# A change to a kernel

A Trainium2 kernel in Tile for eight cores. Each change is traced through the code before it is run; then its result is given, and at the end why.

## The inputs

From the reference program:

~~~python
D_MODEL = 1024
BATCH = 1
SEQ = 512
DEPTH = 2
CHUNK = 64
Q_BLOCK = 128
CONV_K = 4
EPS = 1e-6
GLA_HEADS = 4
GLA_DK = 64
GLA_DV = 128
GLA_QK = GLA_HEADS * GLA_DK
GLA_WIDTH = GLA_HEADS * GLA_DV
GLA_GATE_RANK = 16
GLA_GATE_TEMP = 16.0
DIFF_HEADS = 4
DIFF_DH = 64
DIFF_DV = 2 * DIFF_DH
DIFF_QK = DIFF_HEADS * 2 * DIFF_DH
DIFF_WIDTH = DIFF_HEADS * DIFF_DV
MIX_WIDTH = GLA_WIDTH + DIFF_WIDTH
GLA_CONV_WIDTH = 2 * GLA_QK + GLA_WIDTH
SPLIT_SIZES = (GLA_QK, GLA_QK, GLA_WIDTH, GLA_GATE_RANK, GLA_WIDTH,
               DIFF_QK, DIFF_QK, DIFF_WIDTH, DIFF_WIDTH)
IN_WIDTH = 2 * GLA_QK + 2 * GLA_WIDTH + GLA_GATE_RANK + 2 * DIFF_QK + 2 * DIFF_WIDTH
DEPTH_2 = 1
CHUNK_2 = 128
A_WIDTH = D_MODEL
A_HEADS = 8
A_HEAD_DIM = A_WIDTH // A_HEADS
B_WIDTH = D_MODEL
B_GROUPS = 16
B_GROUP_DIM = B_WIDTH // B_GROUPS
CONV_WIDTH = 3
D_FF = ((8 * D_MODEL // 3 + 127) // 128) * 128
N_IN = 2 * A_WIDTH + 3 * B_WIDTH + 2 * D_MODEL
_drawn_inputs = setup_float32
def setup_float32(seed=0):
    out = dict(first_inputs(seed))
    for name, value in second_inputs(seed + 1).items():
        if name != "x":
            out[name + "_2"] = value
    return out
def setup_float32(seed=0):
    import zlib
    import numpy as np
    out = dict(_drawn_inputs(seed))
    spreads = {}
    factors = {'norm_g': 7.128,
     'w_gk': 3.165,
     'b_gk': 8.0,
     'gla_norm_g': 8.0,
     'qn_g': 8.0,
     'kn_g': 8.0,
     'lam_q1': 5.909,
     'lam_k1': 4.574,
     'lam_q2': 4.798,
     'lam_k2': 6.183,
     'diff_norm_g': 8.0,
     'sgu_norm_2': 200.0,
     'sgu_b_2': 200.0,
     'ffn2_norm_2': 83.912,
     'ffn1_norm_2': 8.0,
     'ffn1_w_in_2': 2.867,
     'ffn1_w_out_2': 2.875,
     'mix_norm_2': 5.925}
    for name, (base, spread) in spreads.items():
        noise = np.random.default_rng([zlib.crc32(name.encode()), seed]).standard_normal(out[name].shape)
        drawn = base * np.exp(spread * noise) if base else spread * noise
        out[name] = __import__('jax').numpy.asarray(drawn.astype(out[name].dtype))
    for name, factor in factors.items():
        out[name] = (out[name] * factor).astype(out[name].dtype)
    return out
def setup_inputs():
    return {k: jnp.asarray(v).astype(jnp.bfloat16) for k, v in setup_float32(0).items()}
~~~

## The kernel

This version passes the check below. Parts that the changes do not touch are left out, as marked.

~~~python
import math
import concourse.bass as bass
from concourse import mybir
from concourse.masks import make_identity
AF = mybir.ActivationFunctionType
ALU = mybir.AluOpType
AX = mybir.AxisListType
F32, BF, F16 = mybir.dt.float32, mybir.dt.bfloat16, mybir.dt.float16
G8 = [list(range(8))]
ALL = ("core_a", "core_b", "hbm")
T = 512
SC1 = 1.0 / 16.0
H = 256
GC = 0.044715
GS = 1.5957691216057308 * GC
SC2 = 1.0 / 256.0
EPS = 1e-6
LAM_INIT = [0.8 - 0.6 * math.exp(-0.3 * l) for l in range(2)]
def input_shard_spec():
    return {
        "norm_g": (None, ALL),
        "w_out": (None, None, ALL),
        "ffn1_norm_2": (None, ALL),
        "mix_norm_2": (None, ALL),
        "ffn2_norm_2": (None, ALL),
        "final_norm_2": (ALL,),
# ... lines 27 to 39 left out
    def __init__(self, slots, w=0.12, wp=0.12):
        self.free = {}
        self.w, self.wp = w, wp
        self.slots = {k: [0.0] * n for k, n in slots.items()}
        self.chains = []
        self.seq = 0
    def add(self, prio, gen, t=0.0):
# ... lines 47 to 99 left out
            self.free[eng] = end + (0.6 if eng == "X" else 0.0)
            for a in rel:
                self.slots[a].append(end + 0.2)
            self.step(c, end + 0.2)
def O(eng, dur, fn, acq=None, rel=None):
    return (eng, dur, fn, acq or "", rel or "")
def kernel(tc, ins, outs):
    nc = tc.nc
# ... lines 108 to 117 stand in the diff
    ):
        uid = [0]
        def sb(shape, dt=F32, tag=None, bufs=1):
            uid[0] += 1
            nm = f"{tag or 't'}_{uid[0]}"
            return pool.tile(shape, dt, name=nm, tag=tag or nm, bufs=bufs)
        def tmpf(tag, shape=(128, H), dt=F32, bufs=2):
            return sb(list(shape), dt, tag=tag, bufs=bufs)
        def psA(shape=(128, 512), dt=F32):
            uid[0] += 1
            return pp.tile(list(shape), dt, name=f"pa{uid[0]}", tag="A", bufs=5)
        def psB(shape=(128, 512), dt=F32):
            uid[0] += 1
            return pp.tile(list(shape), dt, name=f"pb{uid[0]}", tag="B", bufs=3)
        def hsl(h):
            return slice(H * h, H * h + H)
        GA = "R p f -> S p R f"
        GR = "R p f -> S (R p) f"
        A2A = "R p S f -> S p R f"
        def xchg(*items):
            with tc.collective(replica_groups=G8, shared_outs=[o for o, _, _ in items], sems=len(items)) as cc:
                incs = []
                for n, (o, i, kind) in enumerate(items):
                    kw = dict(rearrange=kind) if kind == A2A else dict(repeat=kind)
# ... lines 142 to 149 stand in the diff
                out=rowsA[3 * l : 3 * l + 3, :],
# ... lines 151 to 170 stand in the diff
        make_identity(nc, idb[:])
        id16 = sb([128, 128], F16)
        DVE.tensor_copy(id16[:], idb[:])
        ones_b = sb([128, 128], BF)
        DVE.memset(ones_b[:], 1.0)
        cst = sb([128, 4], F32)
        DVE.memset(cst[:, 0:1], EPS * SC1 * SC1)
# ... lines 178 to 183 stand in the diff
        POOL.memset(blk[:], 0.0)
        POOL.memset(blk[0:64, 0:64], 1.0)
        POOL.memset(blk[64:128, 64:128], 1.0)
        blkf = sb([128, 128], F32)
        POOL.tensor_copy(blkf[:], blk[:])
        scm = sb([128, H], F32)
        POOL.memset(scm[:], 1.0)
        POOL.memset(scm[:].rearrange("p (n c) -> p n c", c=64)[:, :, 0:1], 0.0)
        arow = sb([1, 128], BF)
        POOL.memset(arow[:], 0.0)
        POOL.memset(arow[:, 0:64], 1.0)
        nrow = sb([1, 64], BF)
        POOL.memset(nrow[:], -1e30)
        upad = [sb([128, T + 3], F16) for _ in range(2)]
        for u in upad:
            POOL.memset(u[:, 0:3], 0.0)
# ... lines 200 to 205 stand in the diff
        DVE.tensor_copy(colC0[:], pc0[:, 0:8])
        cc0 = sb([128, 8], F32)
        DVE.tensor_scalar(cc0[:], colC0[:], -44.0, None, op0=ALU.max)
        def sigm(dst, src, scale=-1.0):
            ACT.activation(dst, src, AF.Exp, scale=scale)
            ACT.activation(dst, dst, AF.Ln, bias=1.0)
            ACT.activation(dst, dst, AF.Exp, scale=-1.0)
# ... lines 213 to 217 left out
        DVE.tensor_tensor(cv[:, :, 1], cact[:], cv[:, :, 0], op=ALU.subtract)
        pA = psB([128, 16], BF)
        PE.transpose(pA[:, 0:8], rowsA[:], idb[0:8, 0:8])
# ... lines 221 to 224 left out
        sh16 = sb([128, 2], F16)
        adat = sb([128, 2], F32)
        def ada(l, j):
            pm = psB([128, 2])
            for k in range(8):
                PE.matmul(pm[:], wada[l][:, k, j, :], cv[:, k, :], start=(k == 0), stop=(k == 7))
            DVE.tensor_copy(adat[:], pm[:])
            DVE.scalar_tensor_tensor(
                mod[:, l, j : j + 1],
                adat[:, 0:1],
                adat[:, 1:2],
                colA[:, 3 * l + j : 3 * l + j + 1],
                op0=ALU.add,
                op1=ALU.add,
            )
            if j == 1:
                DVE.tensor_scalar(
                    gs[:, l : l + 1], mod[:, l, 1:2], 1.0, 1.0 if l == 0 else SC1, op0=ALU.add, op1=ALU.mult
                )
                DVE.tensor_tensor(gs[:, l : l + 1], gs[:, l : l + 1], colA[:, 6 + l : 7 + l], op=ALU.mult)
            if j == 0:
                DVE.tensor_copy(sh16[:, l : l + 1], mod[:, l, 0:1])
        ada(0, 1)
        gsall = sb([128, 8, 1], F32)
        shall = [sb([128, 8, 1], F16) for _ in range(2)]
        xchg((gsall[:], gs[:, 0:1], GA))
        win = [sb([128, 8, 512], BF, tag=f"W{i}") for i in range(2)]
        gate(win[0][0:1, 0, 0:1])
        def load_win(l):
            offs = [
                (0, 64, hd * 64 + isd * 1552 + hxd * 64),
                (64, 64, hd * 64 + isd * 1360 + hxd * 64 + 256),
                (128, 128, hd * 128 + isd * 1552 + 512),
                (256, 128, isd * 1552 + hxd * 128 + 1024),
                (384, 128, hd * 128 + isd * 2048 + 1040),
            ]
            for c0, n, off in offs:
                SP.dma_start(
                    out=win[l][:, :, c0 : c0 + n],
# ... lines 264 to 294 stand in the diff
        load_ada(1, 2)
        wo = [sb([128, 8, 128], BF) for _ in range(2)]
        def load_wo(l):
            SP.dma_start(out=wo[l][:], in_=ins["w_out"][l].rearrange("(k p) c -> p k c", p=128))
# ... lines 299 to 337 stand in the diff
        bias_ps = psB([128, 4])
        rB = None
        for t in range(4):
            cs = slice(128 * t, 128 * t + 128)
            p = psA()
            for k in range(8):
                PE.matmul(p[:], whi[:, k, cs], xall[:, k, :], start=(k == 0), stop=(k == 7 and t >= 2))
# ... lines 345 to 350 stand in the diff
                ln0 = sb([128, T], F32, tag="w5")
# ... lines 352 to 358 stand in the diff
                            bias_ps[:, u : u + 1],
                            win[0][:, k, 128 * u : 128 * u + 128],
                            shall[0][:, k, :],
                            start=(k == 0),
                            stop=(k == 7),
# ... lines 364 to 417 stand in the diff
            yield O("ACT", 0.52, lambda: ACT.activation(buf, buf, AF.Exp, scale=-1.0))
        def c_tail(ps_o, zt, zbias, zs, gcol, osc, og, evo, evz, evdone):
            yield evo
            sq = tmpf("sq", dt=BF)
            yield O("ACT", 0.3, lambda: ACT.activation(sq[:], ps_o, AF.Square, scale=osc))
            p = [None]
            def mm():
                p[0] = psB([128, H])
# ... lines 426 to 429 left out
            yield O("DVE", 0.4, lambda: DVE.scalar_tensor_tensor(zsg[:], zt, zbias, zs, op0=ALU.add, op1=ALU.mult))
            ln = tmpf("w1")
            yield O(
                "ACT",
                0.36,
                lambda: ACT.activation(ln[:], p[0][:], AF.Ln, scale=1.0 / 128.0, bias=cst[:, 2:3]),
# ... lines 436 to 438 left out
            yield O("ACT", 0.31, lambda: ACT.activation(ln[:], ln[:], AF.Exp, scale=-0.5))
# ... lines 440 to 444 left out
            t = yield O("DVE", 0.34, lambda: DVE.tensor_tensor(og, ps_o, zsg[:], op=ALU.mult))
            evdone.t = t
        Sst = sb([64, 8, 128], F32, tag="wlo")
        qT = [sb([128, T], F32, tag="dq0"), sb([128, T], F16, tag="dq1")]
        kT = [sb([128, T], F32, tag="dk0"), sb([128, T], F16, tag="dk1")]
        vTs = sb([128, 4, 128], F16, tag="dvT")
        zsA = sb([128, T], F32, tag="zs")
        qvA = sb([128, 2, T], F16, tag="gqv2")
        kvA = sb([128, 4, 192], F16, tag="gkv")
        avA = sb([128, 8], F32, tag="gav")
        prT = [sb([128, 4, 2, T], F16, tag="xtok") for _ in range(1)][0]
# ... lines 456 to 458 left out
        def gla_states(S, h, evkv, evo, po):
            yield evkv
            pu = []
            def um():
                for _ in range(2):
                    pu.append(psB([64, 2, 128]))
# ... lines 465 to 470 left out
            S16 = sb([64, 4, 128], F16, tag="gS16", bufs=2)
            evs = [Ev() for _ in range(4)]
            def rd(n):
                yield evs[n]
                g = 4 * h + n
                yield O("ACT", 0.2, lambda: ACT.activation(S16[:, n, :], Sst[:, g, :], AF.Copy))
# ... lines 477 to 502 left out
        def gla1(l, tmp, bias, og):
            S = Sched({"B": 2, "U": 1})
            evkd, evqv, evdf, evkv = Ev(), Ev(), Ev(), Ev()
            def g_gate():
                gl = sb([16, T], F16, tag="gl")
                yield O("DVE", 0.3, lambda: DVE.tensor_scalar(gl[:], tmp[2][0:16, :], bias[0:16, 2:3], None, op0=ALU.add))
                py = psA()
                yield O("PE", 0.3, lambda: PE.matmul(py[:], nwgk[:, l, :], gl[:], start=True, stop=True))
                y = sb([128, T], F32, tag="w2")
                yield O(
                    "DVE",
                    0.66,
                    lambda: DVE.tensor_scalar(y[:], py[:], nbgk[:, l : l + 1], 40.0, op0=ALU.add, op1=ALU.min),
                )
                yield O("ACT", 0.52, lambda: ACT.activation(y[:], y[:], AF.Exp))
                yield O("ACT", 0.52, lambda: ACT.activation(y[:], y[:], AF.Ln, bias=1.0))
                sp = sb([128, T], F32, tag="w3")
                yield O(
                    "DVE",
                    0.66,
                    lambda: DVE.scalar_tensor_tensor(
                        sp[:], py[:], nbgk[:, l : l + 1], y[:], op0=ALU.add, op1=ALU.max
                    ),
                )
                cs = sb([128, T], F32, tag="w4")
                for h in range(2):
                    yield O(
                        "DVE",
                        0.58,
                        lambda: DVE.tensor_tensor_scan(
                            cs[:, hsl(h)], scm[:], sp[:, hsl(h)], 0.0, op0=ALU.mult, op1=ALU.add
                        ),
                    )
                cs3 = cs[:].rearrange("p (n c) -> p n c", c=64)
                yield O(
                    "DVE",
                    0.6,
                    lambda: DVE.tensor_tensor(
                        df[64:128], cs3[64:128], cs3[64:128, :, 63:64].to_broadcast([64, 8, 64]), op=ALU.subtract
                    ),
                )
                evdf.t = yield O(
                    "ACT", 0.52, lambda: ACT.activation(df[64:128], df[64:128], AF.Exp, scale=1.0 / 16.0)
                )
                yield O(
                    "ACT", 0.1, lambda: ACT.activation(avA[0:64, :], cs3[0:64, :, 63], AF.Exp, scale=-1.0 / 16.0)
                )
            df = sb([128, 8, 64], F32, tag="w5")
            pqv = [psA() for _ in range(2)]
            sg = sb([128, 2, T], F32, tag="gsg")
            evc = [Ev(), Ev()]
            def g_conv(t):
                yield O(
                    "DVE",
                    0.4,
                    lambda: DVE.tensor_scalar(upad[t][:, 3 : 3 + T], tmp[t][:], bias[:, t : t + 1], None, op0=ALU.add),
# ... lines 559 to 565 left out
                yield O("DVE", 0.6, lambda: DVE.tensor_scalar(sg[:, t, :], pqv[t][:], -44.0, None, op0=ALU.max))
                yield from c_sigm(sg[:, t, :])
                evc[t].t = yield O(
                    "DVE", 0.6, lambda: DVE.tensor_tensor(qvA[:, t, :], pqv[t][:], sg[:, t, :], op=ALU.mult)
# ... lines 570 to 590 left out
                evkv.t = yield O("DVE", 0.45, lambda: DVE.tensor_copy(kvA[:], pT[0][:]), None, "B")
# ... lines 592 to 613 left out
        def gla2(l, tmp, bias, og):
            S = Sched({"B": 2, "U": 1})
# ... lines 616 to 629 left out
        def diff_one(i, m, n, evp, l):
# ... lines 631 to 643 left out
            evp.t = yield O(
                "ACT",
                0.25 + n / 1200.0,
                lambda: ACT.activation(
# ... lines 648 to 650 left out
                    bias=nmA[:, i, m : m + 1],
# ... lines 652 to 662 left out
                "DVE", 0.08, lambda: DVE.tensor_tensor(rc[:, 1:2], rc[:, 1:2], nlam[:, l : l + 1], op=ALU.mult)
# ... lines 664 to 698 left out
        def diff1(l, tmp, bias, og):
            S = Sched({"A": 4, "B": 2})
# ... lines 701 to 703 left out
            DVE.tensor_tensor(b2[:], bias[:, 0:1], gqk[:, l : l + 1], op=ALU.mult)
            evq = [Ev(), Ev()]
            evqk = Ev()
            def g_norm(t):
                sq = sb([128, T], sdt, tag=f"w{2+t}")
                yield O("ACT", 0.62, lambda: ACT.activation(sq[:], tmp[t][:], AF.Square, bias=bias[:, t : t + 1]))
                p = [None]
                def mm():
                    p[0] = psB()
# ... lines 713 to 715 left out
                yield O(
                    "ACT",
                    0.57,
                    lambda: ACT.activation(rr[:], p[0][:], AF.Ln, scale=1.0 / 64.0, bias=cst[:, 2:3]),
# ... lines 720 to 722 left out
                yield O("ACT", 0.52, lambda: ACT.activation(rr[:], rr[:], AF.Exp, scale=-0.5))
                if t == 0:
                    evq[0].t = yield O("DVE", 0.6, lambda: DVE.tensor_tensor(q[:], t2[:], rr[:], op=ALU.mult))
                else:
                    evq[1].t = yield O(
                        "DVE",
                        0.66,
                        lambda: DVE.scalar_tensor_tensor(
                            k[:], tmp[1][:], bias[:, 1:2], rr[:], op0=ALU.add, op1=ALU.mult
# ... lines 732 to 736 left out
            def g_q2():
                yield O(
                    "DVE",
                    0.45,
                    lambda: DVE.tensor_scalar(t2[:], tmp[0][:], gqk[:, l : l + 1], b2[:], op0=ALU.mult, op1=ALU.add),
                )
            def g_v():
                v16 = sb([128, T], F16, tag="gkd")
                yield O("DVE", 0.4, lambda: DVE.tensor_scalar(v16[:], tmp[2][:], bias[:, 2:3], None, op0=ALU.add))
                pT = [None]
                def tr():
                    pT[0] = psB([128, 4, 128], F16)
                    for c in range(4):
                        PE.transpose(pT[0][:, c, :], v16[:, 128 * c : 128 * c + 128], id16[:])
                yield O("PE", 0.4, tr, "B")
                yield O("DVE", 0.34, lambda: DVE.tensor_copy(vTs[:], pT[0][:]), None, "B")
            evz = Ev()
            def g_z():
                yield O(
                    "DVE",
                    0.4,
                    lambda: DVE.tensor_scalar(zsA[:], tmp[3][:], bias[:, 3:4], -44.0, op0=ALU.add, op1=ALU.max),
# ... lines 759 to 763 left out
            po = psB([128, H])
# ... lines 765 to 770 left out
            evp = [[Ev(), Ev()] for _ in range(4)]
# ... lines 772 to 777 left out
            S.add(
                1, c_tail(po[:], tmp[3][:, hs_], bias[:, 3:4], zsA[:, hs_], zg[:, l : l + 1], 1.0, og, evo, evz, evd)
            )
            S.run()
        def diff2(l, tmp, bias, og):
            S = Sched({"B": 2})
            z, evo, evd = Ev(), Ev(), Ev()
            z.t = 0.0
            po = psA([128, H])
# ... lines 787 to 790 left out
            S.add(
                3, c_tail(po[:], tmp[3][:, hs_], bias[:, 3:4], zsA[:, hs_], zg[:, l : l + 1], 1.0, og, evo, z, evd)
            )
            S.run()
        def arm(l, h, tmp, bias):
            og = sb([128, H], F16, tag="og", bufs=2)
            with tc.If(pid < 4) as cmp:
                (gla1, gla2)[h](l, tmp, bias, og[:])
            with cmp.Else():
                (diff1, diff2)[h](l, tmp, bias, og[:])
            return og
        def new_hs(dt=F16):
            return sb([128, 8, H], dt, tag="hs", bufs=5)
        fw1 = [sb([128, 8, 704], BF, tag=("Wf", "W1")[i]) for i in range(2)]
        fw2 = [sb([128, 3, 1024], BF, tag=("Va", "xall")[i]) for i in range(2)]
        wm = sb([128, 8, 7, 128], BF)
        wpr_t = sb([128, 3, 8, 128], BF, tag="whi")
        wpr = [wpr_t[:, i] for i in range(3)]
        def ffn_pieces(i):
            w = ins[f"ffn{i+1}_w_in_2"][0]
            w2 = ins[f"ffn{i+1}_w_out_2"][0]
            def p1(kh, gu):
                d = fw1[i][:, 4 * kh : 4 * kh + 4, 352 * gu : 352 * gu + 352]
                return d, lambda: SP.dma_start(
                    out=d,
                    in_=w[512 * kh : 512 * kh + 512, bass.ds(pid * 352 + 2816 * gu, 352)].rearrange(
                        "(k p) c -> p k c", p=128
                    ),
                )
            def p2(k):
                if k < 2:
                    return fw2[i][:, k, :], lambda: SP.dma_start(out=fw2[i][:, k, :], in_=w2[128 * k : 128 * k + 128, :])
                return fw2[i][0:96, 2, :], lambda: SP.dma_start(out=fw2[i][0:96, 2, :], in_=w2[256:352, :])
            return [p1(kh, gu) for kh in range(2) for gu in range(2)] + [p2(k) for k in range(3)]
        def load_wm(j):
            SP.dma_start(
# ... lines 827 to 832 stand in the diff
        ada(1, 2)
        pX = psB([128, 512], BF)
        for c in range(4):
            PE.transpose(pX[:, 128 * c : 128 * c + 128], xo[:, c, :], idb[:])
# ... lines 837 to 850 stand in the diff
        S = Sched({"A": 5, "B": 3, "X": 1})
        def c_send(h, x32, gcol, D, prio):
            xs = tmpf("xs", dt=F16)
            D["evx"], D["evs"] = Ev(), Ev()
            yield O("DVE", 0.26, lambda: DVE.tensor_scalar(xs[:], x32[:], gcol, None, op0=ALU.mult))
            sq = tmpf("sqx", dt=BF)
            r = sb([1, H], F32, tag="ssr", bufs=2)
            def ssq():
                p = [None]
                def mm():
                    p[0] = psB([1, H])
                    PE.matmul(p[0][:], ones_b[:, 0:1], sq[:], start=True, stop=True)
                yield O("PE", 0.15, mm, "B")
                yield O("DVE", 0.33, lambda: DVE.tensor_copy(r[:], p[0][:]), None, "B")
            yield O("ACT", 0.31, lambda: ACT.activation(sq[:], x32[:], AF.Square))
            yield from ssq()
            def ex():
                D["hs"] = new_hs()
                D["ss"] = sb([8, H], F32, tag="ssall", bufs=2)
                xchg((D["hs"][:], xs[:], GA), (D["ss"][:], r[:], GR))
            t = yield O("X", 2.6, ex)
            D["evx"].t = t
        def c_norm(D, sc, epscol):
# ... lines 874 to 876 left out
            def mm():
                p[0] = psB([128, H])
                PE.matmul(p[0][:], ones_f[0:8, :], D["ss"][:], start=True, stop=True)
# ... lines 880 to 882 left out
            yield O(
                "ACT",
                0.36,
                lambda: ACT.activation(
                    r[:], p[0][:], AF.Ln, scale=sc * sc / 1024.0, bias=cst[:, epscol : epscol + 1]
# ... lines 888 to 891 left out
            D["evr"].t = yield O("ACT", 0.31, lambda: ACT.activation(r[:], r[:], AF.Exp, scale=-0.5))
        def c_wout(l, h, oa, xold, gcol, X, D, sc, epscol, prio):
            p = [None]
            def mm():
                p[0] = psA([128, H])
# ... lines 897 to 912 left out
        for h, oa in ((0, oA), (1, oB)):
            S.add(h, c_wout(0, h, oa, xT0[:, hsl(h)], gs[:, 1:2], X, D1[h], SC1, 0, h), 3.0 * h)
        bias1 = sb([128, 4], F32, tag="bias", bufs=2)
        def c_bias():
            bp = [None]
            def mm():
                bp[0] = psB([128, 4])
                for u in range(4):
                    for k in range(8):
                        PE.matmul(
                            bp[0][:, u : u + 1],
                            win[1][:, k, 128 * u : 128 * u + 128],
                            shall[1][:, k, :],
# ... lines 926 to 929 left out
            yield O("DVE", 0.07, lambda: DVE.tensor_copy(bias1[:], bp[0][:]), None, "B")
        S.add(2, c_bias())
        tmp1 = [sb([128, T], F32, tag="mz", bufs=4) for _ in range(4)]
        def c_proj1(h):
            yield (D1[h], "evx")
            yield D1[h]["evx"]
            for t2 in range(2):
                p = [None]
                def mm():
                    p[0] = psA([128, 2, H])
                    for u in range(2):
                        t = 2 * t2 + u
                        for k in range(8):
                            PE.matmul(
                                p[0][:, u, :],
                                win[1][:, k, 128 * t : 128 * t + 128],
# ... lines 946 to 958 left out
                                tmp1[2 * t2 + u][:, hsl(h)], p[0][:, u, :], D1[h]["rb"][:], op=ALU.mult
                            ),
                            None,
                            "A" if u == 1 else None,
                        )
                S.add(3, ev(p, t2))
        S.add(2, c_proj1(0))
        S.add(2, c_proj1(1))
        S.run()
        gate(wm[0:1, 0, 2, 0:1])
        for j in (2, 4, 5, 6):
            load_wm(j)
        for i, nm in enumerate(["w_proj_a_2", "w_proj_b_2", "w_out_2"]):
            SP.dma_start(out=wpr[i], in_=ins[nm][0].rearrange("(k p) c -> p k c", p=128))
        ws_q = sb([128, 128], BF)
        SP.dma_start(out=ws_q[:], in_=ins["sgu_w_2"][0, 0])
        brow = sb([1, 128], BF)
        SP.dma_start(out=brow[:], in_=ins["sgu_b_2"][0])
        gsgu = sb([1, 128], BF)
        SP.dma_start(out=gsgu[:], in_=ins["sgu_norm_2"][0:1, bass.ds(pid * 128, 128)])
        cw2 = sb([3, 128], BF)
        SP.dma_start(out=cw2[:], in_=ins["conv_w_2"][0])
        ogA = arm(1, 0, tmp1, bias1)
        oA = new_hs()
        xchg((oA[:], ogA[:], GA))
        pW = psB([128, 128], BF)
        PE.transpose(pW[:], ws_q[:], idb[:])
        wsT = sb([128, 128], BF)
        DVE.tensor_copy(wsT[:], pW[:])
        pG = psB([128, 128])
# ... lines 989 to 991 left out
        pC2 = psB([128, 4], BF)
        PE.transpose(pC2[:, 0:3], cw2[:], idb[0:3, 0:3])
# ... lines 994 to 996 left out
        for j in range(3):
            DVE.tensor_scalar(diag2[:, j, :], idb[:], colC[:, j : j + 1], None, op0=ALU.mult)
# ... lines 999 to 1001 left out
        ogB = arm(1, 1, tmp1, bias1)
        oB = new_hs()
        xchg((oB[:], ogB[:], GA))
        S = Sched({"A": 5, "B": 3, "Z": 4, "W": 2}, 0.15, 0.75)
        sizes = [128, 128, 96]
        XN = [[None, None] for _ in range(4)]
        DN = [[dict(), dict()] for _ in range(4)]
        def wait_key(d, key):
            yield (d, key)
        def c_ffn(i, h, Xo, Xn, Din, after):
# ... lines 1012 to 1016 left out
            evh = [Ev() for _ in range(3)]
            def tailt(t, p):
# ... lines 1019 to 1022 left out
                gu1 = sb([128, 2, H], F32, tag="mz", bufs=4)
                yield O(
                    "DVE",
                    0.6,
                    lambda: DVE.tensor_tensor(
                        gu1[0:m], p[0][0:m], rb[0:m, :].unsqueeze(1).to_broadcast([m, 2, H]), op=ALU.mult
# ... lines 1029 to 1033 left out
                yield O("DVE", 0.2, lambda: DVE.tensor_scalar(c[0:m, :], gu1[0:m, 0, :], -44.0, None, op0=ALU.max))
# ... lines 1035 to 1043 left out
                for sc, bias_, fn in ((-1.0, None, AF.Exp), (1.0, 1.0, AF.Ln), (-1.0, None, AF.Exp)):
                    yield O(
                        "ACT",
                        0.31,
                        lambda: ACT.activation(c[0:m, :], c[0:m, :], fn, scale=sc, **({"bias": 1.0} if bias_ else {})),
# ... lines 1049 to 1051 left out
                    "DVE", 0.34, lambda: DVE.tensor_tensor(hid[0:m, t, :], w[0:m, :], c[0:m, :], op=ALU.mult), None, "ZW"
                )
            for t in range(3):
                m = sizes[t]
                p = [None]
                def mm():
                    p[0] = psA([128, 2, H])
                    for gu in range(2):
                        c0 = 352 * gu + 128 * t
                        for k in range(8):
                            PE.matmul(
                                p[0][0:m, gu, :],
                                fw1[i][:, k, c0 : c0 + m],
# ... lines 1065 to 1073 left out
            evp = [Ev() for _ in range(4)]
            def evac(s2, p):
                dst = part[:, 2 * s2 : 2 * s2 + 2, :]
                if s2 % 2:
                    evp[s2].t = yield O("ACT", 0.48, lambda: ACT.activation(dst, p[0][:], AF.Copy), None, "A")
                else:
                    evp[s2].t = yield O("DVE", 0.6, lambda: DVE.tensor_copy(dst, p[0][:]), None, "A")
            for s2 in range(4):
                p = [None]
                def mm():
                    p[0] = psA([128, 2, H])
# ... lines 1085 to 1100 left out
            yield O("X", 2.4, lambda: xchg((red[:], part[:], A2A)))
            p = [None]
            def idm():
                p[0] = psA([128, H])
                for s in range(8):
                    PE.matmul(p[0][:], idb[:], red[:, s, :], start=(s == 0), stop=(s == 7))
# ... lines 1107 to 1118 left out
            def f(h, xn):
                yield from c_send(h, xn, gcol, Dn[h], h)
                yield from c_norm(Dn[h], SC2, 1)
# ... lines 1122 to 1124 left out
            hids.append(sb([128, 2, 3, H], BF, tag="Vb"))
            ios.append((sb([128, 2, 8, H], BF, tag="xtok"), sb([128, 2, 8, H], BF, tag="hsq")))
# ... lines 1127 to 1151 left out
                    "DVE", 0.6, lambda: DVE.tensor_tensor(z[:], p[0][:], bc2(Din["rb"]), op=ALU.mult), "Z", "A"
# ... lines 1153 to 1160 left out
                yield O("DVE", 0.34, lambda: DVE.tensor_scalar(q[:], q[:], -44.0 / GS, None, op0=ALU.max))
# ... lines 1162 to 1165 left out
                yield O("DVE", 0.6, lambda: DVE.tensor_tensor(vu[:], z[:], q[:], op=ALU.mult), None, "Z")
# ... lines 1167 to 1173 left out
                yield O("DVE", 0.2, lambda: DVE.tensor_copy(vT[:], pv[0][:]), None, "B")
# ... lines 1175 to 1209 left out
                    "DVE", 0.34, lambda: DVE.tensor_tensor(ya[:], pm[0][:], vu[:, 1, :], op=ALU.mult), None, "B"
# ... lines 1211 to 1218 left out
                yield O("DVE", 0.34, lambda: DVE.tensor_tensor(c[:], p[0][:, 0, :], rb[:], op=ALU.mult), "W")
                yield O("DVE", 0.34, lambda: DVE.tensor_tensor(t[:], p[0][:, 1, :], rb[:], op=ALU.mult), None, "A")
# ... lines 1221 to 1233 left out
                    "DVE", 0.34, lambda: DVE.tensor_tensor(b[:], p[0][:, 0, :], Din["rb"][:], op=ALU.mult), None, "A"
# ... lines 1235 to 1241 left out
                    "DVE", 0.6, lambda: DVE.tensor_tensor(g[:], p[0][:], bc2(Din["rb"]), op=ALU.mult), None, "A"
                )
                yield O("DVE", 0.34, lambda: DVE.tensor_scalar(g[:], g[:], -44.0, None, op0=ALU.max))
# ... lines 1245 to 1269 left out
                "DVE", 0.34, lambda: DVE.tensor_tensor(yb[:], p[0][:], m_["b"][:], op=ALU.mult), None, "B"
# ... lines 1271 to 1289 left out
            yield O("DVE", 0.6, lambda: DVE.tensor_tensor(mm_[:], p[0][:], m_["g"][:], op=ALU.mult), "Z", "A")
            mg = tmpf("mgx", dt=BF)
            yield O("DVE", 0.34, lambda: DVE.tensor_tensor(mg[:], mm_[:, 0, :], mm_[:, 1, :], op=ALU.add), None, "Z")
# ... lines 1293 to 1303 left out
            yield O("DVE", 0.34, lambda: DVE.tensor_tensor(xn[:], p[0][:], XN[1][h][:], op=ALU.add), None, "A")
# ... lines 1305 to 1322 left out
            yield O("DVE", 0.2, lambda: DVE.tensor_scalar(gx[:], xf[:], colB[:, 37:38], None, op0=ALU.mult))
# ... lines 1324 to 1338 left out
            yield O("DVE", 0.2, lambda: DVE.tensor_copy(pay[:], p["f"][:]), None, "B")
            fp = sb([128, 2], F32, tag="ssv", bufs=2)
            yield O("DVE", 0.07, lambda: DVE.tensor_copy(fp[:], p["s"][:]), None, "B")
# ... lines 1342 to 1354 left out
            oo = sb([128, 2, 8, 128], BF, tag=("wlo", "gsg")[h])
            def st(c):
                def f():
                    r0 = 256 * h + 128 * c
                    src = p["fin"][:, :, 128 * c : 128 * c + 128]
                    if c == 0:
                        DVE.tensor_scalar(oo[:, c], src, s[:, c : c + 1], None, op0=ALU.mult)
                    else:
                        ACT.activation(oo[:, c], src, AF.Copy, scale=s[:, c : c + 1])
                    SP.dma_start(out=out[0, r0 : r0 + 128, :], in_=oo[:, c].rearrange("p r f -> p (r f)"))
# ... lines 1365 to 1370 left out
~~~

## The check

Each version is built for the chip and then run in the instruction-level simulator with its race detector on. The run must end, and the outputs must be finite and agree with the reference within bounds. A version can fail by a data race, a semaphore race, a deadlock, NaN or inf, wrong values, a read of memory that it has not written, or a refusal by the build. The simulator fills memory that was never written with NaN and refuses most reads of bytes that still belong to an earlier tile. Tile gives a tile its slot at its first write; tiles of one tag take their slots in the order in which the code first writes them, while other ready work may be reordered; a deadlock over slots is found when the kernel is built.

## Change 1, to the kernel above

~~~diff
--- before.py
+++ after.py
@@ -108,10 +108,6 @@
     out = outs[0]
     PE, ACT, DVE, POOL, SP = nc.tensor, nc.scalar, nc.vector, nc.gpsimd, nc.sync
     ET = mybir.EngineType
-    pid = nc.partition_id()
-    hd = pid % 4
-    isd = pid // 4
-    hxd = hd * isd
     SET_LE = "natural_log_exp_and_others"
     with tc.sbuf_pool(name="sb", bufs=1) as pool, tc.psum_pool(name="ps", bufs=1) as pp, tc.manual_schedule(
         engines={ET.Activation, ET.SP, ET.PE, ET.DVE, ET.Pool}
@@ -142,8 +138,28 @@
                     incs.append(cc.remote_dma_broadcast_einops(o, i, remote_sem=cc.sems[n], **kw))
                 for n, (o, _, _) in enumerate(items):
                     cc.wait_inc(cc.sems[n], incs[n], acquire=[o])
+        x_tok = sb([128, 4, 1024], BF, tag="xtok")
+        def load_x(c):
+            SP.dma_start(
+                out=x_tok[:, 2 * c : 2 * c + 2, :],
+                in_=ins["x"][0, 256 * c : 256 * c + 256, :].rearrange("(c p) d -> p c d", p=128),
+            )
         rowsC = sb([8, 128], BF)
         SP.dma_start(out=rowsC[:], in_=ins["c"][0].rearrange("(k p) -> k p", p=128))
+        load_x(0)
+        pid = nc.partition_id()
+        hd = pid % 4
+        isd = pid // 4
+        hxd = hd * isd
+        wada = [sb([128, 8, 3, 128], BF, tag=("Va", "Vb")[i]) for i in range(2)]
+        def load_ada(l, j):
+            SP.dma_start(
+                out=wada[l][:, :, j, :],
+                in_=ins["w_ada"][l, :, bass.ds(pid * 128 + 1024 * j, 128)].rearrange("(k p) c -> p k c", p=128),
+            )
+        load_ada(0, 1)
+        load_x(1)
+        load_ada(0, 0)
         rowsA = sb([8, 128], BF)
         for l in range(2):
             ACT.dma_start(
@@ -151,20 +167,6 @@
                 in_=ins["b_ada"][l].rearrange("(j c) -> j c", j=3)[:, bass.ds(pid * 128, 128)],
             )
         ACT.dma_start(out=rowsA[6:8, :], in_=ins["norm_g"][:, :])
-        wada = [sb([128, 8, 3, 128], BF, tag=("Va", "Vb")[i]) for i in range(2)]
-        def load_ada(l, j):
-            SP.dma_start(
-                out=wada[l][:, :, j, :],
-                in_=ins["w_ada"][l, :, bass.ds(pid * 128 + 1024 * j, 128)].rearrange("(k p) c -> p k c", p=128),
-            )
-        load_ada(0, 1)
-        x_tok = sb([128, 4, 1024], BF, tag="xtok")
-        for c in range(2):
-            SP.dma_start(
-                out=x_tok[:, 2 * c : 2 * c + 2, :],
-                in_=ins["x"][0, 256 * c : 256 * c + 256, :].rearrange("(c p) d -> p c d", p=128),
-            )
-        load_ada(0, 0)
         def gate(t):
             DVE.memset(t, 0.0)
         idb = sb([128, 128], BF)
@@ -178,6 +180,8 @@
         DVE.memset(cst[:, 1:2], EPS * SC2 * SC2)
         DVE.memset(cst[:, 2:3], EPS)
         ACT.preload_act_table_set(SET_LE)
+        warm = sb([128, 8, 1], F32)
+        xchg((warm[:], cst[:, 0:1], GA))
         ones_f = sb([64, 128], F32)
         POOL.memset(ones_f[:], 1.0)
         blk = sb([128, 128], BF)
@@ -200,6 +204,32 @@
         NB = 40
         rowsB = sb([NB, 128], BF)
         POOL.memset(rowsB[:], 0.0)
+        for half in range(2):
+            cs = slice(64 * half, 64 * half + 64)
+            SP.dma_start(out=rowsB[20:22, cs], in_=ins["qn_g"][:, :])
+            SP.dma_start(out=rowsB[22:24, cs], in_=ins["kn_g"][:, :])
+        SP.dma_start(out=rowsB[16:18, :], in_=ins["gla_norm_g"][:, :])
+        SP.dma_start(out=rowsB[18:20, :], in_=ins["diff_norm_g"][:, :])
+        for i, nm in enumerate(["lam_q1", "lam_k1", "lam_q2", "lam_k2"]):
+            SP.dma_start(out=rowsB[26 + 2 * i : 28 + 2 * i, 0:64], in_=ins[nm][:, :])
+        cw = ins["conv_w"]
+        wgk = sb([16, 2, 128], BF)
+        def load_wgk():
+            for l in range(2):
+                SP.dma_start(
+                    out=rowsB[8 * l : 8 * l + 4, :].rearrange("j (h c) -> j h c", h=2),
+                    in_=cw[l, :, 0:512].rearrange("j (h c) -> j h c", h=2)[:, :, bass.ds(hd * 64, 64)],
+                )
+                SP.dma_start(out=rowsB[8 * l + 4 : 8 * l + 8, :], in_=cw[l, :, bass.ds(hd * 128 + 512, 128)])
+            for half in range(2):
+                cs = slice(64 * half, 64 * half + 64)
+                SP.dma_start(out=rowsB[24:26, cs], in_=ins["b_gk"][:, bass.ds(hd * 64, 64)])
+                SP.dma_start(
+                    out=wgk[:, :, cs], in_=ins["w_gk"][:, :, bass.ds(hd * 64, 64)].rearrange("l r c -> r l c")
+                )
+            for i, nm in enumerate(["ffn1_norm_2", "mix_norm_2", "ffn2_norm_2"]):
+                SP.dma_start(out=rowsB[34 + i : 35 + i, :], in_=ins[nm][:, :])
+            SP.dma_start(out=rowsB[37:38, :], in_=ins["final_norm_2"][:].unsqueeze(0))
         pc0 = psB([128, 16], BF)
         PE.transpose(pc0[:, 0:8], rowsC[:], idb[0:8, 0:8])
         colC0 = sb([128, 8], F32)
@@ -264,31 +294,7 @@
                     in_=ins["w_in"][l, :, bass.ds(off, n)].rearrange("(k p) c -> p k c", p=128),
                 )
         load_win(0)
-        xo = sb([128, 4, 128], BF)
-        SP.dma_start(out=xo[:], in_=ins["x"][0, :, bass.ds(pid * 128, 128)].rearrange("(c p) d -> p c d", p=128))
-        cw = ins["conv_w"]
-        for l in range(2):
-            SP.dma_start(out=rowsB[8 * l : 8 * l + 4, 0:64], in_=cw[l, :, bass.ds(hd * 64, 64)])
-            SP.dma_start(out=rowsB[8 * l : 8 * l + 4, 64:128], in_=cw[l, :, bass.ds(hd * 64 + 256, 64)])
-            SP.dma_start(out=rowsB[8 * l + 4 : 8 * l + 8, :], in_=cw[l, :, bass.ds(hd * 128 + 512, 128)])
-        SP.dma_start(out=rowsB[16:18, :], in_=ins["gla_norm_g"][:, :])
-        SP.dma_start(out=rowsB[18:20, :], in_=ins["diff_norm_g"][:, :])
-        for half in range(2):
-            cs = slice(64 * half, 64 * half + 64)
-            SP.dma_start(out=rowsB[20:22, cs], in_=ins["qn_g"][:, :])
-            SP.dma_start(out=rowsB[22:24, cs], in_=ins["kn_g"][:, :])
-            SP.dma_start(out=rowsB[24:26, cs], in_=ins["b_gk"][:, bass.ds(hd * 64, 64)])
-        for i, nm in enumerate(["lam_q1", "lam_k1", "lam_q2", "lam_k2"]):
-            SP.dma_start(out=rowsB[26 + 2 * i : 28 + 2 * i, 0:64], in_=ins[nm][:, :])
-        for i, nm in enumerate(["ffn1_norm_2", "mix_norm_2", "ffn2_norm_2"]):
-            SP.dma_start(out=rowsB[34 + i : 35 + i, :], in_=ins[nm][:, :])
-        SP.dma_start(out=rowsB[37:38, :], in_=ins["final_norm_2"][:].unsqueeze(0))
-        wgk = sb([16, 2, 128], BF)
-        for l in range(2):
-            for half in range(2):
-                SP.dma_start(
-                    out=wgk[:, l, 64 * half : 64 * half + 64], in_=ins["w_gk"][l, :, bass.ds(hd * 64, 64)]
-                )
+        load_wgk()
         load_ada(0, 2)
         load_ada(1, 1)
         load_ada(1, 0)
@@ -299,39 +305,99 @@
         load_wo(0)
         load_win(1)
         load_wo(1)
+        xo = sb([128, 4, 128], BF)
+        SP.dma_start(out=xo[:], in_=ins["x"][0, :, bass.ds(pid * 128, 128)].rearrange("(c p) d -> p c d", p=128))
         xall = sb([128, 8, T], BF, tag="xall")
-        for k in range(8):
-            pX = psA([128, 512], BF)
-            for c in range(4):
-                PE.transpose(
-                    pX[:, 128 * c : 128 * c + 128], x_tok[:, c, 128 * k : 128 * k + 128], idb[:]
-                )
-            if k % 2:
-                ACT.activation(xall[:, k, :], pX[:], AF.Copy)
-            else:
-                DVE.tensor_copy(xall[:, k, :], pX[:])
         sqx = sb([128, 8, T], BF, tag="hsq")
-        for k in range(8):
-            if k % 2:
-                ACT.activation(sqx[:, k, :], xall[:, k, :], AF.Square)
-            else:
-                POOL.tensor_tensor(sqx[:, k, :], xall[:, k, :], xall[:, k, :], op=ALU.mult)
-        ada(0, 0)
-        xchg((shall[0][:], sh16[:, 0:1], GA))
+        for g in range(2):
+            for k2 in range(4):
+                pX = psA([128, 2, H], BF)
+                for u in range(2):
+                    k = 2 * k2 + u
+                    for c in range(2):
+                        PE.transpose(
+                            pX[:, u, 128 * c : 128 * c + 128], x_tok[:, 2 * g + c, 128 * k : 128 * k + 128], idb[:]
+                        )
+                dst = xall[:, 2 * k2 : 2 * k2 + 2, H * g : H * g + H]
+                if k2 % 2:
+                    ACT.activation(dst, pX[:], AF.Copy)
+                else:
+                    DVE.tensor_copy(dst, pX[:])
+                sdst = sqx[:, 2 * k2 : 2 * k2 + 2, H * g : H * g + H]
+                if k2 % 2:
+                    ACT.activation(sdst, dst, AF.Square)
+                else:
+                    POOL.tensor_tensor(sdst, dst, dst, op=ALU.mult)
+        colB = sb([128, NB], F32)
+        diag = sb([128, 2, 8, 128], F16)
+        lamp = sb([64, 4], F32)
+        nwgk = sb([16, 2, 128], BF)
+        nbgk = sb([128, 2], F32)
+        gqk = sb([128, 2], F32)
+        zg = sb([128, 2], F32)
+        gcol8 = sb([128, 2], F32)
+        lexp = sb([128, 4], F32)
+        nlam = sb([128, 2], F32)
+        g2 = sb([128, 4], F32)
+        def params():
+            pC = psB([128, NB], BF)
+            PE.transpose(pC[:], rowsB[:], idb[0:NB, 0:NB])
+            DVE.tensor_copy(colB[:], pC[:])
+            for l in range(2):
+                for j in range(8):
+                    if l == 0:
+                        DVE.tensor_scalar(diag[:, l, j, :], id16[:], colB[:, j : j + 1], None, op0=ALU.mult)
+                    else:
+                        ACT.activation(diag[:, l, j, :], id16[:], AF.Copy, scale=colB[:, 8 + j : 9 + j])
+            for l in range(2):
+                for q in range(2):
+                    a = 26 + 4 * q + l
+                    DVE.tensor_tensor(
+                        lamp[:, 2 * l + q : 2 * l + q + 1], colB[0:64, a : a + 1], colB[0:64, a + 2 : a + 3], op=ALU.mult
+                    )
+            DVE.tensor_scalar(nwgk[:], wgk[:], -1.0, None, op0=ALU.mult)
+            DVE.tensor_scalar(nbgk[:], colB[:, 24:26], -1.0, None, op0=ALU.mult)
+            DVE.tensor_scalar(gcol8[:], colB[:, 16:18], 0.125, None, op0=ALU.mult)
+            for l in range(2):
+                DVE.tensor_scalar(zg[:, l : l + 1], colB[:, 18 + l : 19 + l], 1.0 - LAM_INIT[l], None, op0=ALU.mult)
+                DVE.scalar_tensor_tensor(
+                    gqk[:, l : l + 1],
+                    colB[:, 20 + l : 21 + l],
+                    0.125,
+                    colB[:, 22 + l : 23 + l],
+                    op0=ALU.mult,
+                    op1=ALU.mult,
+                )
+            pL = psB([128, 4])
+            PE.matmul(pL[:], ones_f[0:64, :], lamp[:], start=True, stop=True)
+            ACT.activation(lexp[:], pL[:], AF.Exp)
+            for l in range(2):
+                DVE.tensor_tensor(
+                    nlam[:, l : l + 1], lexp[:, 2 * l + 1 : 2 * l + 2], lexp[:, 2 * l : 2 * l + 1], op=ALU.subtract
+                )
+                DVE.tensor_scalar(nlam[:, l : l + 1], nlam[:, l : l + 1], -LAM_INIT[l], None, op0=ALU.add)
+            DVE.tensor_scalar(g2[:], colB[:, 34:38], SC2, None, op0=ALU.mult)
         whi = sb([128, 8, 512], F16, tag="whi")
         wlo = sb([128, 8, 256], F16, tag="wlo")
-        for t in range(4):
+        def scale_hi(t):
             cs = slice(128 * t, 128 * t + 128)
             for k in range(8):
                 if t == 2:
                     ACT.activation(whi[:, k, cs], win[0][:, k, cs], AF.Copy, scale=gsall[:, k, :])
                 else:
-                    DVE.tensor_scalar(whi[:, k, cs], win[0][:, k, cs], gsall[:, k, :], None, op0=ALU.mult)
+                    (POOL if t == 3 else DVE).tensor_scalar(
+                        whi[:, k, cs], win[0][:, k, cs], gsall[:, k, :], 1.0, op0=ALU.mult, op1=ALU.mult
+                    )
+        def scale_lo(t):
+            cs = slice(128 * t, 128 * t + 128)
+            for k in range(8):
+                DVE.scalar_tensor_tensor(
+                    wlo[:, k, cs], win[0][:, k, cs], gsall[:, k, :], whi[:, k, cs], op0=ALU.mult, op1=ALU.subtract
+                )
+        for t in range(4):
+            scale_hi(t)
             if t < 2:
-                for k in range(8):
-                    DVE.scalar_tensor_tensor(
-                        wlo[:, k, cs], win[0][:, k, cs], gsall[:, k, :], whi[:, k, cs], op0=ALU.mult, op1=ALU.subtract
-                    )
+                scale_lo(t)
         pss0 = psB()
         tmp = [sb([128, T], F32, tag="mz", bufs=4) for _ in range(4)]
         bias = sb([128, 4], F32, tag="bias", bufs=2)
@@ -345,6 +411,10 @@
             if t < 2:
                 for k in range(8):
                     PE.matmul(p[:], wlo[:, k, cs], xall[:, k, :], start=False, stop=(k == 7))
+            if t == 1:
+                ada(0, 0)
+                xchg((shall[0][:], sh16[:, 0:1], GA))
+                params()
             if t == 0:
                 for k in range(8):
                     PE.matmul(pss0[:], ones_b[:], sqx[:, k, :], start=(k == 0), stop=(k == 7))
@@ -352,7 +422,7 @@
                 ACT.activation(ln0[:], pss0[:], AF.Ln, scale=1.0 / 1024.0, bias=cst[:, 2:3])
                 rB = sb([128, T], F32, tag="rB0")
                 ACT.activation(rB[:], ln0[:], AF.Exp, scale=-0.5)
-            if t == 2:
+            if t == 3:
                 for u in range(4):
                     for k in range(8):
                         PE.matmul(
@@ -364,54 +434,6 @@
                         )
                 DVE.tensor_copy(bias[:], bias_ps[:])
             DVE.tensor_tensor(tmp[t][:], p[:], rB[:], op=ALU.mult)
-        pC = psB([128, NB], BF)
-        PE.transpose(pC[:], rowsB[:], idb[0:NB, 0:NB])
-        colB = sb([128, NB], F32)
-        DVE.tensor_copy(colB[:], pC[:])
-        diag = sb([128, 2, 8, 128], F16)
-        for l in range(2):
-            for j in range(8):
-                if l == 0:
-                    DVE.tensor_scalar(diag[:, l, j, :], id16[:], colB[:, j : j + 1], None, op0=ALU.mult)
-                else:
-                    ACT.activation(diag[:, l, j, :], id16[:], AF.Copy, scale=colB[:, 8 + j : 9 + j])
-        lamp = sb([64, 4], F32)
-        for l in range(2):
-            for q in range(2):
-                a = 26 + 4 * q + l
-                DVE.tensor_tensor(
-                    lamp[:, 2 * l + q : 2 * l + q + 1], colB[0:64, a : a + 1], colB[0:64, a + 2 : a + 3], op=ALU.mult
-                )
-        nwgk = sb([16, 2, 128], BF)
-        DVE.tensor_scalar(nwgk[:], wgk[:], -1.0, None, op0=ALU.mult)
-        nbgk = sb([128, 2], F32)
-        DVE.tensor_scalar(nbgk[:], colB[:, 24:26], -1.0, None, op0=ALU.mult)
-        gqk = sb([128, 2], F32)
-        zg = sb([128, 2], F32)
-        gcol8 = sb([128, 2], F32)
-        DVE.tensor_scalar(gcol8[:], colB[:, 16:18], 0.125, None, op0=ALU.mult)
-        for l in range(2):
-            DVE.tensor_scalar(zg[:, l : l + 1], colB[:, 18 + l : 19 + l], 1.0 - LAM_INIT[l], None, op0=ALU.mult)
-            DVE.scalar_tensor_tensor(
-                gqk[:, l : l + 1],
-                colB[:, 20 + l : 21 + l],
-                0.125,
-                colB[:, 22 + l : 23 + l],
-                op0=ALU.mult,
-                op1=ALU.mult,
-            )
-        pL = psB([128, 4])
-        PE.matmul(pL[:], ones_f[0:64, :], lamp[:], start=True, stop=True)
-        lexp = sb([128, 4], F32)
-        ACT.activation(lexp[:], pL[:], AF.Exp)
-        nlam = sb([128, 2], F32)
-        for l in range(2):
-            DVE.tensor_tensor(
-                nlam[:, l : l + 1], lexp[:, 2 * l + 1 : 2 * l + 2], lexp[:, 2 * l : 2 * l + 1], op=ALU.subtract
-            )
-            DVE.tensor_scalar(nlam[:, l : l + 1], nlam[:, l : l + 1], -LAM_INIT[l], None, op0=ALU.add)
-        g2 = sb([128, 4], F32)
-        DVE.tensor_scalar(g2[:], colB[:, 34:38], SC2, None, op0=ALU.mult)
         def c_sigm(buf, prio=0):
             yield O("ACT", 0.52, lambda: ACT.activation(buf, buf, AF.Exp, scale=-1.0))
             yield O("ACT", 0.52, lambda: ACT.activation(buf, buf, AF.Ln, bias=1.0))
@@ -827,6 +849,16 @@
                 out=wm[:, :, j, :],
                 in_=ins["w_in_2"][0, :, bass.ds(pid * 128 + 1024 * j, 128)].rearrange("(k p) c -> p k c", p=128),
             )
+        gate(fw1[0][0:1, 0, 0:1])
+        for _, f in ffn_pieces(0)[:4]:
+            f()
+        for j in (1, 0, 3):
+            load_wm(j)
+        for _, f in ffn_pieces(0)[4:]:
+            f()
+        ogA = arm(0, 0, tmp, bias)
+        oA = new_hs()
+        xchg((oA[:], ogA[:], GA))
         ada(0, 2)
         ada(1, 1)
         ada(1, 0)
@@ -837,14 +869,6 @@
         xT0 = sb([128, T], F32, tag="xT0")
         DVE.tensor_copy(xT0[:], pX[:])
         xchg((shall[1][:], sh16[:, 1:2], GA))
-        gate(fw1[0][0:1, 0, 0:1])
-        for _, f in ffn_pieces(0):
-            f()
-        for j in (1, 0, 3):
-            load_wm(j)
-        ogA = arm(0, 0, tmp, bias)
-        oA = new_hs()
-        xchg((oA[:], ogA[:], GA))
         ogB = arm(0, 1, tmp, bias)
         oB = new_hs()
         xchg((oB[:], ogB[:], GA))
~~~

### Trace

1. Hunks in order.
 - Hunk 1 removes `pid`, `hd`, `isd`, `hxd` from the top.
 - Hunk 2 adds `x_tok` (tag `xtok`) and `load_x` early, redefines `pid` and the rest after `load_x(0)`, and moves `wada` (tags `Va`, `Vb`) with its first loads.
 - Hunk 3 drops the old `wada`/`x_tok` block.
 - Hunk 4 adds `warm` [128,8,1] F32 and one `xchg` of `cst[:, 0:1]`.
 - Hunk 5 moves the `rowsB` loads up and puts the pid-dependent ones with `wgk` into `load_wgk()`.
 - Hunk 6 replaces the old parameter loads by `load_wgk()` and removes `xo` there.
 - Hunk 7 puts `xo` later, splits the `xall`/`sqx` loop into two halves, adds `params()`, and moves the t=3 scaling to POOL.
 - Hunks 8 and 9 call `ada(0, 0)`, the `shall[0]` exchange and `params()` at t=1, and the bias matmuls at t=3.
 - Hunk 10 removes the old parameter block.
 - Hunks 11 and 12 move the ffn loads, the wm loads and `arm(0, 0)` ahead of `ada(0, 2)`, `ada(1, 1)`, `ada(1, 0)`. Tags: `Wf`, `Va`.

2. Does anything read `pid` before its new line? `load_x(0)` and the `rowsC` load use constant slices. `rowsA`, `load_ada`, `load_wgk` and `load_win` run after the assignment. `arm` is called much later. The lines before the new assignment that are printed do not use it. Closed by `pid = nc.partition_id()` standing before `load_ada(0, 1)`.

3. `x_tok`: `load_x(0)` writes [:, 0:2, :] from rows 0..255, and `load_x(1)` writes [:, 2:4, :] from rows 256..511. The transposes read index `2 * g + c`: 0, 1, 2, 3. Every block is written. Next under tag `xtok` is `prT`, inside the arms, after all `x_tok` reads.

4. The warm exchange: `warm` is written by eight cores' `cst[:, 0:1]`, which `DVE.memset(cst[:, 0:1], ...)` wrote before. Input is [128,1] F32, output [128,8,1] F32, the same shapes as `gs[:, 0:1]` into `gsall`. No one reads `warm`, and `cc.wait_inc` still consumes the increments. It is 32 bytes per partition, so space is no question.

5. `rowsB`: `POOL.memset(rowsB[:], 0.0)` stands before all loads. Rows 0..15 come from conv_w, 16..19 from the norm gains, 20..25 from qn, kn and b_gk, 26..33 from lam, 34..37 from the norms. The rearranged conv load takes [4, 2, 64] at `hd * 64` in each half, so columns 0..63 come from offset hd·64 and 64..127 from 256 + hd·64, as before. `wgk` gets [16, 2, 64] per half through `l r c -> r l c`. Both sides have three dims with the partition first on the SBUF side. Same bytes as the removed block.

6. The halved transposes: `pX` is [128, 2, 256] BF, 1 KiB, inside one bank. Trip g=0, k2=0 writes u=0 (k=0) and u=1 (k=1), columns 0..255 each; the last trip, g=1, k2=3, covers k=6,7 and tokens 256..511. `dst` is `xall[:, 2*k2:2*k2+2, 256*g:256*g+256]`, the matching shape. POOL reads and writes only `xall` and `sqx` in SBUF, so the rule that GpSimd cannot touch PSUM is kept. Transposes overwrite without accumulating, so four in a bank do not disturb one another.

7. POOL at t=3: `whi[:, k, cs]`, `win[0][:, k, cs]` and `gsall[:, k, :]` are all SBUF, the scalar being a [128,1] F32 operand. The extra multiply by 1.0 changes nothing.

8. PSUM tag `B`, three slots: do the new calls at t=1 exhaust it? A slot is taken at the first write. At t=0 `pss0` is written, then read by the Ln and released. At t=1 `pm`, `pC` and `pL` are written and each is read by a following copy or activation. `bias_ps` is first written at t=3. At most three are live and none waits on a later one. Closed.

9. Who writes what `params()` reads? `colB` comes from `pC`, which comes from `rowsB`; `id16`, `ones_f` and `wgk` are written earlier. `gs`, `sh16`: `ada(0, 0)` writes `sh16[:, 0:1]` just before its exchange. `shall[0]` is read at t=3, after the exchange at t=1. `bias` is copied at t=3 before the arm. Closed.

10. Hunk 11 against the tags. `fw2[0]` is `sb([128, 3, 1024], BF, tag="Va")` with `bufs=1`; `wada[0]` is tag `Va` as well, also `bufs=1`. So one slot serves both. The new order is:
 - `for _, f in ffn_pieces(0)[4:]: f()`, which are `SP.dma_start(out=fw2[i][:, k, :], ...)`, the first writes of `fw2[0]`;
 - `ogA = arm(0, 0, tmp, bias)`;
 - `ada(0, 2)`, with `PE.matmul(pm[:], wada[l][:, k, j, :], ...)` at l=0, j=2, reading `wada[0]`.

 Previously `ada(0, 2)` came before `ffn_pieces(0)`, so every `wada[0]` reader preceded the first `fw2[0]` write. Now eight readers follow it. The pieces `[:4]` write `fw1[0]`, tag `Wf`, and are not concerned.

11. Can the slot still be handed over by running PE ahead of SP? The release of `wada[0]` depends on all its accessors, so it needs the eight matmuls of `ada(0, 2)`. The `fw2[0]` DMA on SP needs that release. Taken alone, PE's `ada(0, 2)` needs only `wada[0]`, `cv` and a `B` slot, so PE could run it while SP waits. Between the two, however, stands `arm`, which opens `with tc.If(pid < 4) as cmp:`. An `If` is scheduled as a discrete unit, and instructions inside cannot be interleaved with those outside. PE is an ordered engine under `tc.manual_schedule`, so its `ada(0, 2)` cannot move ahead of the arm's matmuls. SP is ordered as well, so the `fw2[0]` DMAs stay before the branch.

12. The cycle then reads: the `fw2[0]` DMA, traced before the `If`, has to be placed before that unit; it needs slot `Va`; `Va` needs `ada(0, 2)`; `ada(0, 2)` lies after the `If`; the `If` comes after the DMA. No schedule breaks it, for there is one `Va` slot. It would dissolve only if the branch left SP outside its ordering, for which no printed line speaks.

13. Remaining moves. `wada[1]` (tag `Vb`) is read in `ada(1, 1)` and `ada(1, 0)` and the next `Vb` tile, `hids`, is written far later. `wm` has its own tag; its loads need no released slot. `xo` is loaded before `pX` and its transposes. `gs[:, 1:2]` is still written by `ada(1, 1)` before `c_wout` reads it. These close.

14. Weighing. The early hunks hold: operands legal, bytes written before they are read, PSUM slots sufficient. The decisive fault is the inversion on tag `Va`: `fw2[0]` is first written before the `If`, and the last reads of `wada[0]` come after it. It does not depend on timing, and a deadlock over slots is found while the kernel is built, before any wrong value could appear. The forecast is a deadlock.

Verdict before the run: it deadlocks (chance of passing: 8 in 100).

### Result

The version deadlocked.

~~~text
concourse.bass_interp.DeadlockException: Deadlock detected!
Tile Va_95_548 (needed by I-560, InstDMACopy from kernel.py::844) is waiting for a slot of tag 'Va' of pool 'sb' (bufs=1); all of that tag's slots are held by Va_3_113.
If the tiles on a line above must be live at the same time, raise bufs= for their tag or give some of them another tag.
Core 0, ins I-561, InstDMACopy from kernel.py::844 deadlocked waiting for instruction I-560, InstDMACopy from kernel.py::844 to start in instruction I-561
Core 0, ins I-562, InstDMACopy from kernel.py::845 deadlocked waiting for instruction I-561, InstDMACopy from kernel.py::844 to start in instruction I-562
Core 0, ins I-564, BassTileConditionalBlock from kernel.py::819 deadlocked waiting for instruction I-562, InstDMACopy from kernel.py::845 to start in instruction I-564
Core 0, ins I-764, InstRemoteDMABroadcastHostgenTriggerAnt from kernel.py::134 deadlocked waiting for instruction I-564, BassTileConditionalBlock from kernel.py::819 to start in instruction I-764
Core 0, ins I-765, InstRegisterAlu from kernel.py::134 deadlocked waiting for instruction I-764, InstRemoteDMABroadcastHostgenTriggerAnt from kernel.py::134 to start in instruction I-765
Core 0, ins I-766, InstRemoteDMABroadcastHostgenTriggerAnt from kernel.py::138 deadlocked waiting for instruction I-764, InstRemoteDMABroadcastHostgenTriggerAnt from kernel.py::134 to complete in instruction I-766
Core 0, ins I-766, InstRemoteDMABroadcastHostgenTriggerAnt from kernel.py::138 deadlocked waiting for instruction I-651, InstTensorTensor from kernel.py::467 to complete in instruction I-766
Core 0, ins I-766, InstRemoteDMABroadcastHostgenTriggerAnt from kernel.py::138 deadlocked waiting for instruction I-762, InstTensorTensor from kernel.py::467 to complete in instruction I-766
Core 0, ins I-766, InstRemoteDMABroadcastHostgenTriggerAnt from kernel.py::138 deadlocked waiting for instruction I-765, InstRegisterAlu from kernels/tile_own_8c85436
~~~

## Trying a fix

Steps 10 to 12 found this fault. Waiting tile `Va_95_548` is `fw2[0]`, needed by I-560 (line 844); holder `Va_3_113` is `wada[0]`. I-564, the conditional block from line 819, follows the DMAs up to I-562, so `ada(0, 2)` behind `arm(0, 0)` never frees the slot.

~~~diff
--- before.py
+++ after.py
@@ -855,10 +855,10 @@
         for j in (1, 0, 3):
             load_wm(j)
-        for _, f in ffn_pieces(0)[4:]:
-            f()
         ogA = arm(0, 0, tmp, bias)
         oA = new_hs()
         xchg((oA[:], ogA[:], GA))
         ada(0, 2)
+        for _, f in ffn_pieces(0)[4:]:
+            f()
         ada(1, 1)
         ada(1, 0)
~~~

The arm now needs no `Va` handover, and all reads of `wada[0]` stand before the first write of `fw2[0]`, as in the passing kernel. The early arm, `fw1[0]` and `wm` loads stay. No tile or space is added; the first reader of `fw2[0]` comes much later. The remaining risk is a race that the deadlock hid, through the warm exchange or the exchange of `shall[1]` now standing after that of `oA`. It weighs moderately. Chance of passing: 80 in 100.

The patched version passed the check.

The pass confirms that `ada(0, 2)`, written ahead of the three `fw2[0]` loads, lets them take the slot; the patched version was not run on a chip. The patch cures the fault and adds no order beyond that. It gives up issuing those loads before the arm: they now wait for the matmuls of `ada(0, 2)`, which PE runs after its part of the arm. Moving `ada(0, 2)` alone ahead of them is an untried alternative. That the first reader of `fw2[0]` "comes much later" leans on left-out lines.

## Why change 1 failed

A tile keeps its slot until all its accessors are done, and an `If` is scheduled as one unit. The first is Tile's rule; that the tile waits for a slot of `Va` stands in the message. Before the change, `ada(0, 2)` was written ahead of both `ffn_pieces(0)` and the arm, so the release never had to cross the block.

The printed part of the message stops before the matmuls of `ada(0, 2)`; that last link is read from the code, and the patch, which moves only the three loads, bears it out.

On a chip. The build stops while the instructions are being ordered, so no program exists and nothing reaches a chip.

The trace in hindsight. Step 10 decided it, and steps 11 and 12 closed the cycle through the conditional block. Step 12 left open whether SP is ordered before the branch; the result settles that it is.

Step 8 holds: `pss0` is done at t=0, each of the t=1 tiles is evacuated by a copy or an activation, and `bias_ps` takes its slot only at its first matmul, at t=3.

Step 4 is false where it says that `cc.wait_inc` "still consumes the increments": as called here it executes nothing and declares the count. There are no later uses of `warm`. Step 13 leaves out a reader of `wada[1]`, `ada(1, 2)`; it too comes before `hids`. Neither changes the outcome.

Steps 3 and 13 lean in part on left-out lines: what lies around the uses of `prT` and `hids` is not all printed. The deciding steps 10 to 12 do not.

To carry over. When a change moves DMA loads or a conditional block earlier, list every tile sharing a tag with the moved writes. Where no slot of that tag is left free, check that the last reader of the tile to be replaced does not itself have to come after the waiting write. Here the block put it there; in the patched version that reader follows the block as well, but the write follows the reader.
